# A change to a kernel

A Trainium2 kernel in Tile. Each change is traced through the code before it is run; then its result is given, and at the end why.

## The inputs

From the reference program:

~~~python
D_MODEL = 2048
BATCH = 1
SEQ = 256
DEPTH = 1
DEC_BATCH = 1
DEC_SEQ = 32
PAST_LEN = 128
CHUNK = 64
QBLK = 128
N_MEM = 256
EPS = 1e-6
A_HEADS = 8
A_KV_HEADS = 2
A_HEAD_DIM = 128
A_WIDTH = A_HEADS * A_HEAD_DIM
A_KV_WIDTH = A_KV_HEADS * A_HEAD_DIM
IDX_HEADS = 16
IDX_DIM = 64
TOPK_MAX = 256
IDX_SCALE = (IDX_DIM * IDX_HEADS) ** -0.5
B_WIDTH = 2048
B_HEAD_DIM = 64
B_HEADS = B_WIDTH // B_HEAD_DIM
B_GROUPS = 4
B_HPG = B_HEADS // B_GROUPS
B_STATE = 128
B_CONV = 4
B_CONV_DIM = B_WIDTH + 2 * B_GROUPS * B_STATE
M_HEADS = 4
M_HEAD_DIM = 256
M_WIDTH = M_HEADS * M_HEAD_DIM
N_BRANCH = 3
IN_SPLITS = (A_WIDTH, A_KV_WIDTH, A_KV_WIDTH, IDX_HEADS * IDX_DIM, IDX_DIM, IDX_HEADS, A_WIDTH,
             B_WIDTH, B_CONV_DIM, B_HEADS, M_WIDTH, M_WIDTH, N_BRANCH * D_MODEL)
IN_COLS = sum(IN_SPLITS)
kernel_name = 'dsa_ssd_gated_parallel_streaming_step'
_first_inputs = setup_inputs
_narrow_inputs = setup_inputs
~~~

The reference program's inputs, by name, type and shape:

~~~text
x_prompt: float32 [1, 256, 2048]
x_sample: float32 [1, 32, 2048]
mem_prompt: float32 [1, 256, 2048]
cache_attn_k: float32 [1, 1, 128, 2, 128]
cache_attn_v: float32 [1, 1, 128, 2, 128]
cache_idx_k: float32 [1, 1, 128, 64]
state_conv: float32 [1, 1, 3, 3072]
state_ssm: float32 [1, 1, 32, 64, 128]
cache_mem_k: float32 [1, 1, 256, 4, 256]
cache_mem_v: float32 [1, 1, 256, 4, 256]
norm_in: float32 [1, 2048]
w_in: float32 [1, 2048, 17008]
conv_w: float32 [1, 4, 3072]
conv_b: float32 [1, 3072]
dt_bias: float32 [1, 32]
a_log: float32 [1, 32]
d_skip: float32 [1, 32]
ssm_norm: float32 [1, 2048]
norm_mem: float32 [1, 2048]
w_mem_kv: float32 [1, 2048, 2048]
w_pa: float32 [1, 1024, 2048]
w_pb: float32 [1, 2048, 2048]
w_pm: float32 [1, 1024, 2048]
w_o: float32 [1, 2048, 2048]
norm_final: float32 [2048]
~~~

## The kernel

This version passes the check below.

~~~python
from contextlib import ExitStack
import concourse.bass as bass
import concourse.tile as tile
from concourse import mybir
from concourse._compat import with_exitstack
F32 = mybir.dt.float32
F32R = mybir.dt.float32r
AF = mybir.ActivationFunctionType
OP = mybir.AluOpType
AX = mybir.AxisListType
P = 128
TP = 256
TS = 32
T = TP + TS
EPS = 1e-6
NEG = -1e30
NOADM = -3e38
SENT = -3.4e38
FMAX = 3.4028234663852886e38
COLS = ((0, 128, 128), (128, 256, 128), (256, 288, 32))
N_MQ, N_IQ, N_AK, N_AV, N_AQ, N_MZ, N_XBC, N_G = 8, 8, 2, 2, 8, 8, 24, 16
class Names:
    pass
@with_exitstack
def step_kernel(ctx, tc, ins, outs):
    nc = tc.nc
    V, S, G, PE = nc.vector, nc.scalar, nc.gpsimd, nc.tensor
    PS = bass.MemoryType.PSUM
    const = ctx.enter_context(tc.tile_pool(name="const", bufs=1))
    wpool = ctx.enter_context(tc.tile_pool(name="wpool", bufs=3))
    big = ctx.enter_context(tc.tile_pool(name="big", bufs=1))
    tmp = ctx.enter_context(tc.tile_pool(name="tmp", bufs=6))
    evp = ctx.enter_context(tc.tile_pool(name="evp", bufs=4))
    stp = ctx.enter_context(tc.tile_pool(name="stp", bufs=12))
    psum = ctx.enter_context(tc.tile_pool(name="psum", bufs=3, space=PS))
    dram = ctx.enter_context(tc.tile_pool(name="dram", bufs=1, space=bass.MemoryType.DRAM))
    ctx.enter_context(tc.manual_schedule())
    def ps():
        return psum.tile([P, 512], F32, tag="ps", bufs=3, name="ps")
    def sd():
        return psum.tile([P, 512], F32, tag="sd", bufs=5, name="sd")
    def t2(n=512):
        return tmp.tile([P, n], F32, tag="t2", name="t2")
    def ev(n=T):
        return evp.tile([P, n], F32, tag="ev", name="ev")
    def st(n=8):
        return stp.tile([P, n], F32, tag="st", name="st")
    def slot(tag, shape, dt=F32):
        return big.tile(shape, dt, tag=tag, name=tag)
    def mm(out, lhsT, rhs, start=True, stop=True):
        PE.matmul(out, lhsT, rhs, start=start, stop=stop)
    N = Names()
    N.memraw = slot("A", [P, 16, 256])
    N.memh = slot("B", [P, 16, 256], F32R)
    N.meml = slot("C", [P, 16, 256], F32R)
    N.x = slot("D", [P, 16, T])
    xh = const.tile([P, 16, T], F32R, name="xh", tag="xh")
    xl = const.tile([P, 16, T], F32R, name="xl", tag="xl")
    X = (xh, xl)
    S.preload_act_table_set("natural_log_exp_and_others")
    g_mem = const.tile([P, 16], F32, name="g_mem")
    S.dma_start(g_mem, ins["cols"][:, 0:16])
    nc.sync.dma_start(N.memraw[:, 0:1], ins["memT"][:, 0:1])
    cols = const.tile([P, 272], F32, name="cols")
    g_in, g_ssm, g_fin, d_col = (cols[:, 16 * i:16 * i + 16] for i in range(1, 5))
    cw = cols[:, 80:176].rearrange("p (c i) -> p c i", c=24)
    cbias = cols[:, 176:200]
    cst = cols[:, 200:272].rearrange("p (c i) -> p c i", c=24)
    eps = const.tile([P, 1], F32, name="eps")
    V.memset(eps, EPS)
    ones = const.tile([P, P], F32, name="ones")
    G.memset(ones, 1.0)
    ident = const.tile([P, P], F32, name="ident")
    warm = sd()
    for _ in range(8):
        mm(warm[:, 0:P], ones, ones)
    G.affine_select(ident, ones, pattern=[[1, P]], compare_op=OP.is_equal, fill=0.0, base=0,
                    channel_multiplier=-1)
    tri = const.tile([P, P], F32, name="tri")
    G.affine_select(tri, ones, pattern=[[1, P]], compare_op=OP.is_ge, fill=0.0, base=0,
                    channel_multiplier=-1)
    def rsqrt(v, p, n, size):
        r, u = t2(n), t2(n)
        S.activation(r, p, AF.Ln, scale=1.0 / size, bias=eps)
        V.tensor_scalar(v, p, 1.0 / size, EPS, OP.mult, OP.add)
        S.activation(r, r, AF.Exp, scale=-0.5)
        V.scalar_tensor_tensor(u, r, -0.5, r, OP.mult, OP.mult)
        V.tensor_tensor(u, u, v, OP.mult)
        V.scalar_tensor_tensor(v, u, 1.5, r, OP.add, OP.mult)
    def sumsq(acc, src, first, eng=G):
        if first:
            eng.tensor_tensor(acc, src, src, OP.mult)
        else:
            q = ev(acc.shape[1])
            eng.tensor_tensor(q, src, src, OP.mult)
            eng.tensor_tensor(acc, acc, q, OP.add)
    def split_hi(dst, k, src):
        S.activation(dst[0][:, k], src, AF.Copy)
    def split_lo(dst, k, src):
        V.tensor_tensor(dst[1][:, k], src, dst[0][:, k].bitcast(F32), OP.subtract)
    jobs = []
    conv = []
    state = {"c": 0}
    def strip(halves, mov, evac, n=T):
        box = {}
        for j, ap in enumerate(halves):
            def go(wh, wl, j=j):
                hi, lo = getattr(N, mov) if isinstance(mov, str) else mov
                if j == 0:
                    box["p"] = ps()
                p = box["p"][:, 0:n]
                k0 = 8 * j
                last = j == len(halves) - 1
                for i in range(8):
                    mm(p, wh[:, i], hi[:, k0 + i], j == 0 and i == 0, False)
                    mm(p, wh[:, i], lo[:, k0 + i], False, False)
                for i in range(8):
                    mm(p, wl[:, i], hi[:, k0 + i], False, last and i == 7)
                if last:
                    evac(p)
            jobs.append((ap, [P, 8, P], go))
    def mv_block(c, evac):
        box = {}
        for j in range(8):
            def go(wh, wl, j=j):
                if j == 0:
                    box["p"] = [ps(), ps()]
                for w in (wh, wl):
                    for i in range(2):
                        k = 2 * j + i
                        for m in range(2):
                            p = box["p"][m]
                            a = slice(m * P, m * P + P)
                            mm(p, N.memh[:, k, a], w[:, i], k == 0 and w is wh, k == 15 and w is wl)
                            if w is wh:
                                mm(p, N.meml[:, k, a], w[:, i], False, False)
                if j == 7:
                    evac(box["p"])
            jobs.append((ins["w_mv"][c, j], [P, 2, 512], go))
    def hook(f):
        jobs.append((None, None, f))
    def convert():
        i = state["c"]
        if i >= len(jobs):
            return
        state["c"] += 1
        ap, shape, go = jobs[i]
        if ap is None:
            if shape == "now":
                go()
            else:
                conv.append((None, None, go))
            return convert()
        raw = wpool.tile(shape, F32, tag="wr", name="wr")
        nc.sync.dma_start(raw, ap)
        wh = wpool.tile(shape, F32R, tag="wh", name="wh")
        wl = wpool.tile(shape, F32R, tag="wl", name="wl")
        S.activation(wh, raw, AF.Copy)
        V.tensor_tensor(wl, raw, wh.bitcast(F32), OP.subtract)
        conv.append((wh, wl, go))
    queue, active = [], []
    width = {"n": 2}
    def side(*gens):
        queue.extend(gens)
    chains = []
    clock = {"t": 0}
    def turn(key, gap):
        while clock["t"] < clock.get(key, 0):
            yield
        clock[key] = clock["t"] + gap
    def later(*fs):
        chains.append(list(fs))
    def step():
        clock["t"] += 1
        for c in list(chains):
            c.pop(0)()
            if not c:
                chains.remove(c)
        for e in list(active):
            if e[1] > 0:
                e[1] -= 1
                continue
            try:
                e[1] = (next(e[0]) or 1) - 1
            except StopIteration:
                active.remove(e)
        while queue and len(active) < width["n"]:
            g = queue.pop(0)
            try:
                active.append([g, (next(g) or 1) - 1])
            except StopIteration:
                pass
    done = {}
    def mark(n):
        done[n] = done.get(n, 0) + 1
    def need(n, k=1):
        while done.get(n, 0) < k:
            yield
    def drain():
        while queue or active or chains:
            step()
    def run():
        while conv:
            wh, wl, go = conv.pop(0)
            if wh is None:
                go()
                continue
            convert()
            go(wh, wl)
            step()
    N.mkT = slot("E", [P, 8, 256])
    N.mv = slot("F", [P, 2, 1024])
    N.mr = evp.tile([P, 258], F32, tag="ya", bufs=2, name="mr")
    N.xr = evp.tile([P, T], F32, tag="ya", bufs=2, name="xr")
    def mem_load(k0, n, eng=None):
        (eng or nc.sync).dma_start(N.memraw[:, k0:k0 + n], ins["memT"][:, k0:k0 + n])
    def mem_split(k0, n):
        for k in range(k0, k0 + n):
            g = g_mem[:, k:k + 1]
            S.activation(N.memh[:, k], N.memraw[:, k], AF.Copy, scale=g)
            V.scalar_tensor_tensor(N.meml[:, k], N.memraw[:, k], g, N.memh[:, k].bitcast(F32),
                                   OP.mult, OP.subtract)
    def mem_squares():
        yield 9
        N.macc = t2()
        sq = []
        for i in range(8):
            m = N.memraw[:, 2 * i:2 * i + 2].rearrange("p k t -> p (k t)")
            q = N.macc if i == 0 else t2()
            G.tensor_tensor(q, m, m, OP.mult)
            if i:
                sq.append(q)
            if i % 2:
                yield
                for q in sq:
                    V.tensor_tensor(N.macc, N.macc, q, OP.add)
                sq = []
        V.tensor_tensor(N.macc[:, 0:256], N.macc[:, 0:256], N.macc[:, 256:512], OP.add)
        mark("macc")
    def mem_rstd():
        assert done["macc"]
        p = sd()
        mm(p[:, 0:256], ones, N.macc[:, 0:256])
        for m in range(2):
            mm(p[:, 256 + m:257 + m], N.macc[:, m * P:m * P + P], ones[:, 0:1])
        rsqrt(N.mr, p[:, 0:258], 258, 2048)
    def ev_mk(s):
        def f(p):
            if s < 6:
                S.activation(N.mkT[:, s], p, AF.Copy)
                return
            if s == 6:
                mem_rstd()
                for a in (0, 3):
                    V.tensor_tensor(N.mkT[:, a:a + 3], N.mkT[:, a:a + 3],
                                    N.mr[:, None, 0:256].to_broadcast([P, 3, 256]), OP.mult)
            V.tensor_tensor(N.mkT[:, s], p, N.mr[:, 0:256], OP.mult)
            if s == 7:
                G.dma_start(outs["mem_k"], N.mkT)
        return f
    def mk_rows(k0, nk, box):
        def go(wh, wl):
            if k0 == 0:
                box["p"] = [sd()[:, 0:256] for _ in range(4)]
            for n, (w, m) in enumerate(((wh, N.memh), (wh, N.meml), (wl, N.memh))):
                for s in range(4):
                    for i in range(nk):
                        mm(box["p"][s], w[:, s, i], m[:, k0 + i], k0 == 0 and n == 0 and i == 0,
                           k0 + nk == 16 and n == 2 and i == nk - 1)
            if k0 + nk == 16:
                for s in range(4):
                    ev_mk(s)(box["p"][s])
        a = ins["w_mk"][0:4, k0 // 8, :, k0 % 8:k0 % 8 + nk].rearrange("s p k c -> p s k c")
        jobs.append((a, [P, 4, nk, P], go))
    def ev_mv(c):
        def f(pp):
            for m in range(2):
                S.activation(N.mv[:, m, 512 * c:512 * c + 512], pp[m], AF.Copy, scale=N.mr[:, 256 + m:257 + m])
            G.dma_start(outs["mem_v"][:, :, 512 * c:512 * c + 512], N.mv[:, :, 512 * c:512 * c + 512])
        return f
    def x_norm():
        yield 3
        acc = ev()
        for k in range(0, 16, 2):
            G.dma_start(N.x[:, k:k + 2], ins["xT"][:, k:k + 2])
            if k % 4:
                yield
        yield
        for k in range(16):
            q = acc if k == 0 else ev()
            S.activation(q, N.x[:, k], AF.Square)
            if k:
                G.tensor_tensor(acc, acc, q, OP.add)
            if k % 3 == 2:
                yield
        yield 3
        p = sd()
        mm(p[:, 0:T], ones, acc)
        yield
        rsqrt(N.xr, p[:, 0:T], T, 2048)
        yield
        for k in range(16):
            V.scalar_tensor_tensor(N.x[:, k], N.x[:, k], g_in[:, k:k + 1], N.xr, OP.mult, OP.mult)
            later(lambda k=k: split_hi(X, k, N.x[:, k]), lambda k=k: split_lo(X, k, N.x[:, k]))
            yield
        mark("x")
    ROWS = ((0, 1), (1, 1), (2, 1), (3, 1), (4, 2), (6, 2), (8, 2), (10, 2), (12, 2), (14, 2))
    box = {}
    for k0, nk in ROWS:
        if k0 >= 3:
            jobs.append((None, "now", lambda k0=k0, nk=nk: mem_split(k0, nk)))
        mk_rows(k0, nk, box)
    for s in range(4, 8):
        strip([ins["w_mk"][s, h] for h in range(2)], (N.memh, N.meml), ev_mk(s), 256)
    for c in range(2):
        mv_block(c, ev_mv(c))
    mem_split(0, 1)
    convert()
    mem_load(1, 1)
    mem_split(1, 1)
    convert()
    mem_load(2, 2)
    mem_split(2, 1)
    convert()
    S.dma_start(cols[:, 16:272], ins["cols"][:, 16:272])
    for k in (4, 6):
        mem_load(k, 2)
    for k in (8, 12):
        mem_load(k, 4, G)
    dts = const.tile([P, 64], F32, name="dts")
    dtb, alog = dts[:, 0:32], dts[:, 32:64]
    G.dma_start(dts, bass.AP(tensor=ins["dts"].tensor, offset=ins["dts"].offset, ap=[[0, P], [1, 64]]))
    sel = const.tile([P, P], F32, name="sel")
    side(mem_squares(), x_norm())
    wi = {"s": 0}
    def proj(n_, evac):
        for j in range(n_):
            s = wi["s"]
            wi["s"] += 1
            strip([ins["w_in"][s, h] for h in range(2)], X, lambda p, j=j: evac(j, p))
    off = {"o": 0}
    def cut(w, d=None):
        o = off["o"]
        off["o"] += w
        a = N.am[:, o:o + w]
        return a if d is None else a.rearrange("p (a b) -> p a b", a=d)
    def begin_x():
        drain()
        assert done["x"]
        for c in range(1, 4):
            V.tensor_tensor(sel[:, 0:32], ident[:, 0:32] if c == 1 else sel[:, 0:32],
                            ident[:, 32 * c:32 * c + 32], OP.add)
        for c in range(1, 4):
            V.tensor_copy(sel[:, 32 * c:32 * c + 32], sel[:, 0:32])
        N.mqT = slot("G", [P, 8, T])
        cmem = slot("A", [P, 16, 256])
        G.dma_start(cmem[:, 0:8], ins["cache_mem_k"])
        G.dma_start(cmem[:, 8:16], ins["cache_mem_v"])
        N.cmk = cmem[:, 0:8]
        N.cmv = cmem[:, 8:16].rearrange("p (m a) c -> p m (a c)", m=2)
        N.am = slot("C", [P, 4608])
        N.IK, N.aKT, N.KS = cut(416), cut(2 * T, 2), cut(320, 2)
        N.aVT, N.VP, N.Vc, N.Vn = cut(2 * T, 2), cut(512, 2), cut(256), cut(256)
        N.acc, N.work, N.bias = cut(544), cut(544), cut(544)
        G.dma_start(N.IK[0:64, 256:384], ins["cache_idx_k"])
        G.dma_start(N.IK[64:128, 256:384], ins["cache_idx_k"])
        G.dma_start(N.KS[:, :, 0:128], ins["cache_attn_k"])
        G.dma_start(N.Vc, ins["cache_attn_v"])
    hook(begin_x)
    proj(N_MQ, lambda j, p: S.activation(N.mqT[:, j], p, AF.Copy))
    def softmax(p, c, width_, scale):
        m = st()
        V.tensor_reduce(m[:, 0:c], p.rearrange("p (i k) -> p i k", i=c), AX.X, OP.max, negate=True)
        V.tensor_scalar(m[:, 2:2 + c], m[:, 0:c], scale, None, OP.mult)
        e = t2()[:, 0:c * width_]
        for i in range(c):
            a = slice(i * width_, (i + 1) * width_)
            S.activation(e[:, a], p[:, a], AF.Exp, scale=scale, bias=m[:, 2 + i:3 + i],
                         accum_out=m[:, 4 + i:5 + i])
        V.reciprocal(m[:, 6:6 + c], m[:, 4:4 + c])
        for i in range(c):
            a = slice(i * width_, (i + 1) * width_)
            V.tensor_scalar(e[:, a], e[:, a], m[:, 6 + i:7 + i], None, OP.mult)
        return e
    def m_head(h):
        p = sd()
        for i in range(2):
            for e in range(2):
                mm(p[:, i * 256:i * 256 + 256], N.mqT[:, 2 * h + e, i * P:i * P + P], N.mkT[:, 2 * h + e],
                   e == 0, e == 1)
        yield
        e = softmax(p, 2, 256, 1.0 / 16)
        yield 2
        q = sd()
        for k in range(2):
            for i in range(2):
                PE.transpose(q[:, k * 256 + i * P:k * 256 + i * P + P],
                             e[:, i * 256 + k * P:i * 256 + k * P + P], ident)
        yield
        pt = t2()
        S.activation(pt, q, AF.Copy)
        yield
        o = sd()
        for d in range(2):
            for k in range(2):
                c = h * 256 + d * P
                mm(o[:, d * 256:d * 256 + 256], N.mv[:, k, c:c + P], pt[:, k * 256:k * 256 + 256],
                   k == 0, k == 1)
        yield
        S.activation(N.OTm[:, 2 * h:2 * h + 2, 0:TP], o.rearrange("p (d t) -> p d t", d=2), AF.Copy)
        mark("m")
    def m_sample():
        p = sd()[:, 0:256]
        for h in range(4):
            for e in range(2):
                mm(p[32 * h:32 * h + 32], N.mqT[:, 2 * h + e, TP:T], N.cmk[:, 2 * h + e], e == 0, e == 1)
        yield
        e = softmax(p, 1, 256, 1.0 / 16)
        yield 2
        q = sd()[:, 0:256]
        for k in range(2):
            PE.transpose(q[:, k * P:k * P + P], e[:, k * P:k * P + P], ident)
        yield
        pt = t2()[:, 0:256]
        S.activation(pt, q, AF.Copy)
        yield
        o = sd()
        for h in range(4):
            for d in range(2):
                j = 2 * h + d
                for k in range(2):
                    c = h * 256 + d * P
                    mm(o[:, 32 * j:32 * j + 32], N.cmv[:, k, c:c + P], pt[:, k * P + 32 * h:k * P + 32 * h + 32],
                       k == 0, k == 1)
        yield
        S.activation(N.OTm[:, :, TP:T], o[:, 0:256].rearrange("p (j t) -> p j t", j=8), AF.Copy)
        mark("m")
    def begin_m():
        N.OTm = slot("H", [P, 8, T])
        N.mi = t2(3 * P)
        side(*[m_head(h) for h in range(4)], m_sample())
    hook(begin_m)
    wt = const.tile([P, 3, 64], F32, name="wt")
    ws = const.tile([P, 4], F32, name="ws")
    def misc(j, p):
        S.activation(N.IK[0:64, 0:TP], p[0:64, 0:TP], AF.Copy)
        S.activation(N.IK[0:64, 384:416], p[0:64, TP:T], AF.Copy)
        S.activation(N.mi[64:128, 0:TP], p[64:128, 0:TP], AF.Copy)
        S.activation(N.mi[64:128, TP:TP + P].rearrange("p (a b) -> p a b", a=4),
                     p[64:128, None, TP:T].to_broadcast([64, 4, 32]), AF.Copy)
        G.dma_start(N.IK[64:128, 0:TP], N.IK[0:64, 0:TP])
        G.dma_start(N.IK[64:128, 384:416], N.IK[0:64, 384:416])
        G.dma_start(outs["idx_k"][:, 0:TP], N.IK[0:64, 0:TP])
        G.dma_start(outs["idx_k"][:, TP:T], N.IK[0:64, 384:416])
        side(g_misc())
    dt = const.tile([P, 96], F32, name="dt")
    cum = const.tile([P, 96], F32, name="cum")
    ecE = const.tile([P, 96], F32, name="ecE")
    dde = const.tile([P, 96], F32, name="dde")
    scr = dram.tile([32, T], F32, name="scr")
    def g_misc():
        yield
        p = sd()
        for i in range(3):
            PE.transpose(p[:, 64 * i:64 * i + 64], N.mi[64:128, P * i:P * i + P], ident[64:128, 64:128])
        yield
        S.activation(wt, p[:, 0:192].rearrange("p (i c) -> p i c", i=3), AF.Copy)
        yield
        u, e, z, q, a = (t2(96) for _ in range(5))
        v3 = lambda t: t.rearrange("p (i h) -> p i h", i=3)
        V.tensor_tensor(v3(u), wt[:, :, 32:64], dtb[:, None, :].to_broadcast([P, 3, 32]), OP.add)
        V.tensor_scalar(wt[:, :, 0:16], wt[:, :, 0:16], 1.0 / 32, None, OP.mult)
        for c in range(4):
            V.tensor_copy(ws[32 * c:32 * c + 32], wt[32 * c:32 * c + 32, 2, c:16:4])
        mark("misc")
        V.scalar_tensor_tensor(e, u, -1.0, u, OP.mult, OP.max)
        S.activation(e, e, AF.Exp, scale=-1.0)
        S.activation(a[:, 0:32], alog, AF.Exp)
        yield
        V.tensor_scalar(z, e, 2.0, None, OP.add)
        V.reciprocal(z, z)
        V.tensor_tensor(z, z, e, OP.mult)
        V.tensor_tensor(q, z, z, OP.mult)
        V.tensor_scalar(e, q, 1.0 / 17, None, OP.mult)
        for n in (15, 13, 11, 9, 7, 5, 3):
            V.scalar_tensor_tensor(e, e, 1.0 / n, q, OP.add, OP.mult)
        yield
        V.scalar_tensor_tensor(e, e, 1.0, z, OP.add, OP.mult)
        V.tensor_scalar(u, u, 0.0, None, OP.max)
        V.scalar_tensor_tensor(dt, e, 2.0, u, OP.mult, OP.add)
        V.scalar_tensor_tensor(v3(u), v3(dt), -1.0, a[:, None, 0:32].to_broadcast([P, 3, 32]),
                               OP.mult, OP.mult)
        yield
        p = sd()
        for i, (c0, c1, n) in enumerate(COLS):
            h = slice(32 * i, 32 * i + 32)
            mm(p[0:n, h], tri[0:n, 0:n], u[0:n, h])
            mm(p[:, 96 + 32 * i:128 + 32 * i], ones[0:n], u[0:n, h])
        yield
        V.tensor_copy(cum[:, 0:64], p[:, 0:64])
        V.tensor_copy(cum[0:32, 64:96], p[0:32, 64:96])
        V.tensor_tensor(dde[:, 0:64], p[:, 96:160], cum[:, 0:64], OP.subtract)
        V.tensor_tensor(dde[0:32, 64:96], p[0:32, 160:192], cum[0:32, 64:96], OP.subtract)
        S.activation(ecE, p[:, 96:192], AF.Exp)
        S.activation(dde[:, 0:64], dde[:, 0:64], AF.Exp)
        S.activation(dde[0:32, 64:96], dde[0:32, 64:96], AF.Exp)
        yield
        p = sd()
        for i, (c0, c1, n) in enumerate(COLS):
            PE.transpose(p[0:32, c0:c1], cum[0:n, 32 * i:32 * i + 32], ident[0:n, 0:n])
        yield
        cumT = t2(T)[0:32]
        V.tensor_copy(cumT, p[0:32, 0:T])
        G.dma_start(scr, cumT)
    proj(1, misc)
    def begin_a():
        ia = slot("B", [P, 16, T])
        N.iqT, N.aqT = ia[:, 0:8], ia[:, 8:16]
    hook(begin_a)
    def score(j):
        yield from need("misc")
        ps_ = [sd(), sd()]
        for q, k in ((0, 128), (128, 256)):
            for e in range(2):
                a = slice(64 * e, 64 * e + 64)
                mm(ps_[e][:, q:q + k], N.iqT[a, j, q:q + 128], N.IK[a, 0:k])
        yield
        for e in range(2):
            h = 2 * j + e
            r = t2()[:, 0:384]
            S.activation(r, ps_[e][:, 0:384], AF.Relu)
            for i, a in enumerate((slice(0, 128), slice(128, 384))):
                w = wt[:, i, h:h + 1]
                if h == 0:
                    V.tensor_scalar(N.acc[:, a], r[:, a], w, None, OP.mult)
                else:
                    V.scalar_tensor_tensor(N.acc[:, a], r[:, a], w, N.acc[:, a], OP.mult, OP.add)
        mark("score")
    def score_sample():
        yield from need("score", 8)
        pp = []
        for b in range(2):
            p = sd()
            pp.append(p)
            for r in range(2):
                for c in range(4):
                    h = 4 * (2 * b + r) + c
                    a = slice(64 * (h % 2), 64 * (h % 2) + 64)
                    mm(p[32 * c:32 * c + 32, 160 * r:160 * r + 160], N.iqT[a, h // 2, TP:T], N.IK[a, 256:416])
        yield
        s = N.acc[:, 384:544]
        for b in range(2):
            r_ = t2()[:, 0:320]
            S.activation(r_, pp[b][:, 0:320], AF.Relu)
            for r in range(2):
                w = ws[:, 2 * b + r:2 * b + r + 1]
                q = r_[:, 160 * r:160 * r + 160]
                if b == 0 and r == 0:
                    V.tensor_scalar(N.work[:, 0:160], q, w, None, OP.mult)
                else:
                    V.scalar_tensor_tensor(N.work[:, 0:160], q, w, N.work[:, 0:160], OP.mult, OP.add)
        yield
        p = sd()
        mm(p[:, 0:160], sel, N.work[:, 0:160])
        yield
        V.tensor_copy(s, p[:, 0:160])
        mark("score")
    def select():
        yield from need("score", 9)
        for c in (64, 320):
            V.memset(N.acc[0:64, c:c + 64], NOADM)
        for r in range(8):
            for i, a in enumerate((slice(0, 128), slice(128, 384), slice(384, 544))):
                if i == 2 and r >= 5:
                    continue
                src = N.acc if r == 0 else N.work
                m8 = st()
                V.max(m8, src[:, a])
                V.match_replace(N.work[:, a], m8, src[:, a], SENT)
            yield
        V.tensor_scalar(N.bias, N.work, SENT, NEG, OP.not_equal, OP.mult)
        V.tensor_scalar(N.work, N.acc, -1.0, None, OP.mult)
        V.tensor_tensor(N.work, N.work, N.acc, OP.max)
        V.tensor_scalar(N.work, N.work, FMAX, NEG, OP.is_gt, OP.mult)
        V.tensor_tensor(N.bias, N.bias, N.work, OP.add)
        for c in (64, 320):
            V.memset(N.bias[0:64, c:c + 64], NEG)
        mark("select")
    def ev_iq(j, p):
        S.activation(N.iqT[:, j], p, AF.Copy)
        side(score(j))
        if j == 7:
            side(score_sample(), select())
    proj(N_IQ, ev_iq)
    def ev_ak(j, p):
        S.activation(N.aKT[:, j], p, AF.Copy)
        V.tensor_copy(N.KS[:, j, 128:160], p[:, TP:T])
        if j == 1:
            G.dma_start(outs["attn_k"], N.aKT)
    def g_av():
        yield
        p, q = sd(), sd()
        for i, (c0, c1, n) in enumerate(COLS):
            for j in range(2):
                o = p[:, 256 * i + P * j:256 * i + P * j + P] if i < 2 else q[0:32, P * j:P * j + P]
                PE.transpose(o, N.aVT[:, j, c0:c1], ident)
        yield
        S.activation(N.VP, p.rearrange("p (i c) -> p i c", i=2), AF.Copy)
        V.tensor_copy(N.Vn[0:32], q[0:32, 0:256])
        mark("select")
    def ev_av(j, p):
        S.activation(N.aVT[:, j], p, AF.Copy)
        if j == 1:
            G.dma_start(outs["attn_v"], N.aVT)
            side(g_av())
    proj(N_AK, ev_ak)
    proj(N_AV, ev_av)
    proj(N_AQ, lambda j, p: S.activation(N.aqT[:, j], p, AF.Copy))
    def ev_mz(j, p):
        assert done["m"] == 5
        if j == 0:
            N.ym = (slot("E", [P, 8, T], F32R), slot("F", [P, 8, T], F32R))
        g = ev()
        S.activation(g, p, AF.Silu)
        V.tensor_tensor(g, g, N.OTm[:, j], OP.mult)
        later(lambda: split_hi(N.ym, j, g), lambda: split_lo(N.ym, j, g))
        if j == 4:
            width["n"] = 4
            side(*[a_head(h) for h in range(8)], a_sample(0), a_sample(1))
    proj(N_MZ, ev_mz)
    ASC = 128 ** -0.5
    KEYS = (slice(0, 128), slice(128, 384))
    def a_head(h):
        yield from need("select", 2)
        yield from turn("a", 4)
        kv = h // 4
        p = sd()
        mm(p[:, 0:128], N.aqT[:, h, 0:128], N.aKT[:, kv, 0:128])
        mm(p[:, 128:384], N.aqT[:, h, 128:256], N.aKT[:, kv, 0:256])
        yield
        s = t2()[:, 0:384]
        V.scalar_tensor_tensor(s, p[:, 0:384], ASC, N.bias[:, 0:384], OP.mult, OP.add)
        m = st()
        for i, a in enumerate(KEYS):
            V.tensor_reduce(m[:, i:i + 1], s[:, a], AX.X, OP.max, negate=True)
            S.activation(s[:, a], s[:, a], AF.Exp, bias=m[:, i:i + 1], accum_out=m[:, 2 + i:3 + i])
        yield
        V.reciprocal(m[:, 4:6], m[:, 2:4])
        for i, a in enumerate(KEYS):
            V.tensor_scalar(s[:, a], s[:, a], m[:, 4 + i:5 + i], None, OP.mult)
        yield 2
        q = sd()
        for i in range(3):
            PE.transpose(q[:, P * i:P * i + P], s[:, P * i:P * i + P], ident)
        yield
        pt = t2()[:, 0:384]
        S.activation(pt, q[:, 0:384], AF.Copy)
        yield 2
        o = sd()
        c = slice(P * kv, P * kv + P)
        mm(o[:, 0:128], N.VP[:, 0, c], pt[:, 0:128])
        mm(o[:, 128:256], N.VP[:, 0, c], pt[:, 128:256], True, False)
        mm(o[:, 128:256], N.VP[:, 1, c], pt[:, 256:384], False, True)
        yield
        yield from need("OTa")
        S.activation(N.OTa[:, h, 0:TP], o[:, 0:256], AF.Copy)
    def a_sample(kv):
        yield from need("select", 2)
        yield from turn("a", 4)
        p = sd()[:, 0:160]
        for c in range(4):
            mm(p[32 * c:32 * c + 32], N.aqT[:, 4 * kv + c, TP:T], N.KS[:, kv])
        yield
        s = t2()[:, 0:160]
        V.scalar_tensor_tensor(s, p, ASC, N.bias[:, 384:544], OP.mult, OP.add)
        m = st()
        V.tensor_reduce(m[:, 0:1], s, AX.X, OP.max, negate=True)
        S.activation(s, s, AF.Exp, bias=m[:, 0:1], accum_out=m[:, 1:2])
        yield
        V.reciprocal(m[:, 2:3], m[:, 1:2])
        V.tensor_scalar(s, s, m[:, 2:3], None, OP.mult)
        yield 2
        q = sd()
        PE.transpose(q[:, 0:128], s[:, 0:128], ident)
        PE.transpose(q[0:32, 128:256], s[:, 128:160], ident)
        yield
        pt = t2()[:, 0:256]
        S.activation(pt[:, 0:128], q[:, 0:128], AF.Copy)
        S.activation(pt[0:32, 128:256], q[0:32, 128:256], AF.Copy)
        yield 2
        o = sd()[:, 0:128]
        c = slice(P * kv, P * kv + P)
        mm(o, N.Vc[:, c], pt[:, 0:128], True, False)
        mm(o, N.Vn[0:32, c], pt[0:32, 128:256], False, True)
        yield
        yield from need("OTa")
        S.activation(N.OTa[:, 4 * kv:4 * kv + 4, TP:T], o.rearrange("p (c t) -> p c t", c=4), AF.Copy)
    cso = const.tile([P, 24, 6], F32, name="cso")
    order = list(range(4)) + list(range(16, 24)) + list(range(4, 16))
    def begin_xbc():
        N.OTa = slot("H", [P, 8, T])
        mark("OTa")
        N.xs = slot("D", [P, 16, T])
        N.bc = slot("G", [P, 8, T])
    def ev_xbc(n, p):
        c = order[n]
        u = t2(296)
        G.memset(u[:, 0:3], 0.0)
        G.tensor_copy(u[:, 259:262], cst[:, c])
        S.activation(u[:, 3:259], p[:, 0:TP], AF.Copy)
        S.activation(u[:, 262:294], p[:, TP:T], AF.Copy)
        G.tensor_copy(cso[:, c, 0:3], u[:, 256:259])
        G.tensor_copy(cso[:, c, 3:6], u[:, 291:294])
        y = t2(296)
        V.tensor_scalar(y[:, 0:291], u[:, 0:291], cw[:, c, 0:1], cbias[:, c:c + 1], OP.mult, OP.add)
        for i in (1, 2):
            V.scalar_tensor_tensor(y[:, 0:291], u[:, i:i + 291], cw[:, c, i:i + 1], y[:, 0:291], OP.mult, OP.add)
        d = N.xs[:, c] if c < 16 else N.bc[:, c - 16]
        for a, b, m in ((0, 0, TP), (TP, 259, TS)):
            V.scalar_tensor_tensor(d[:, a:a + m], u[:, b + 3:b + 3 + m], cw[:, c, 3:4], y[:, b:b + m],
                                   OP.mult, OP.add)
        if n % 4 == 3:
            d = N.xs[:, c - 3:c + 1] if c < 16 else N.bc[:, c - 19:c - 15]
            later(lambda: S.activation(d, d, AF.Silu))
        if n == 23:
            G.dma_start(outs["conv"], cso)
    hook(begin_xbc)
    proj(N_XBC, ev_xbc)
    def begin_scan():
        drain()
        N.hh = slot("A", [P, 2, 2048])
        G.dma_start(N.hh[:, 1], ins["state_ssm"])
        xd = slot("B", [P, 4608])
        N.Lt = xd[:, 0:8 * T].rearrange("p (h t) -> p h t", h=8)
        N.xdt = xd[:, 8 * T:8 * T + 1536].rearrange("p (i c) -> p i c", i=3)
        N.ecB = xd[:, 8 * T + 1536:8 * T + 1536 + 640].rearrange("p (j t) -> p j t", j=4)
        N.merged = slot("C", [P, 16, T])
        width["n"] = 1
        side(*[scan(g) for g in range(4)])
    def heads(a):
        return a.rearrange("p (h c) -> p h c", h=8)
    def scan(g):
        hs = slice(512 * g, 512 * g + 512)
        Lt, xdt, ecB, hh, xs = N.Lt, N.xdt, N.ecB, N.hh, N.xs
        B_, C_ = N.bc[:, g], N.bc[:, 4 + g]
        src = scr[0:1]
        def col(t, i, n):
            c = 32 * i + 8 * g
            return t[0:n, c:c + 8, None].to_broadcast([n, 8, 64])
        G.dma_start(Lt, bass.AP(tensor=src.tensor, offset=src.offset + 8 * g * T,
                                ap=[[0, P], [T, 8], [1, T]]))
        for e in range(2):
            G.dma_start(ecB[64 * e:64 * e + 64],
                        bass.AP(tensor=src.tensor, offset=src.offset + (8 * g + e) * T + P,
                                ap=[[0, 64], [2 * T, 4], [1, 160]]))
        pc, pb = sd(), sd()
        for i, (c0, c1, n) in enumerate(COLS):
            mm(pc[0:n, c0:c1], B_[:, c0:c1], C_[:, c0:c1])
        for i, (c0, c1, n) in enumerate(COLS):
            PE.transpose(pb[0:n, P * i:P * i + P], B_[:, c0:c1], ident)
        yield
        cbm, bt = t2(T), t2(384)
        V.tensor_tensor(cbm[:, 0:256].rearrange("p (i t) -> p i t", i=2),
                        pc[:, 0:256].rearrange("p (i t) -> p i t", i=2),
                        tri[:, None, :].to_broadcast([P, 2, P]), OP.mult)
        V.tensor_tensor(cbm[0:32, 256:288], pc[0:32, 256:288], tri[0:32, 0:32], OP.mult)
        S.activation(bt[:, 0:256], pb[:, 0:256], AF.Copy)
        S.activation(bt[0:32, 256:384], pb[0:32, 256:384], AF.Copy)
        yield
        px = []
        for i, (c0, c1, n) in enumerate(COLS):
            p = sd()
            px.append(p)
            for j in range(4):
                PE.transpose(p[0:n, P * j:P * j + P], xs[:, 4 * g + j, c0:c1], ident)
        yield
        def xd(i):
            n = COLS[i][2]
            V.tensor_tensor(heads(xdt[0:n, i]), heads(px[i][0:n]), col(dt, i, n), OP.mult)
        def ddx(i):
            n = COLS[i][2]
            d = t2()
            G.tensor_tensor(heads(d[0:n]), heads(xdt[0:n, i]), col(dde, i, n), OP.mult)
            return d
        def decay(*rs):
            for r in rs:
                for i, (c0, c1, n) in enumerate(COLS):
                    h = 32 * i + 8 * g + r
                    V.tensor_scalar(Lt[0:n, r, c0:c1], Lt[0:n, r, c0:c1], cum[0:n, h:h + 1], 0.0,
                                    OP.subtract, OP.min)
        def mask(eng, r0, r1):
            eng.tensor_tensor(Lt[:, r0:r1, 0:256], Lt[:, r0:r1, 0:256],
                              cbm[:, None, 0:256].to_broadcast([P, r1 - r0, 256]), OP.mult)
        xd(0)
        xd(1)
        yield
        xd(2)
        d = ddx(0)
        decay(0, 1)
        yield
        decay(2, 3)
        S.activation(ecB, ecB, AF.Exp)
        p = sd()
        mm(p, bt[:, 0:128], d)
        yield
        decay(4, 5)
        S.activation(Lt[:, 0:4, 0:256], Lt[:, 0:4, 0:256], AF.Exp)
        S.activation(hh[:, 0, hs], p, AF.Copy)
        yield
        decay(6, 7)
        mask(G, 0, 2)
        yield
        S.activation(Lt[:, 4:8, 0:256], Lt[:, 4:8, 0:256], AF.Exp)
        S.activation(Lt[0:32, :, 256:288], Lt[0:32, :, 256:288], AF.Exp)
        mask(V, 2, 4)
        yield
        mask(V, 4, 6)
        mask(G, 6, 8)
        G.tensor_tensor(Lt[0:32, :, 256:288], Lt[0:32, :, 256:288],
                        cbm[0:32, None, 256:288].to_broadcast([32, 8, 32]), OP.mult)
        yield 2
        po = []
        def out(j):
            p = sd()
            s = 4 * g + j
            po.append(p)
            for i, (c0, c1, n) in enumerate(COLS):
                for e in range(2):
                    r = 2 * j + e
                    mm(p[64 * e:64 * e + 64, c0:c1], xdt[0:n, i, 64 * r:64 * r + 64], Lt[0:n, r, c0:c1])
            cs = slice(P * s, P * s + P)
            mm(p[:, 288:416], hh[:, 0, cs], C_[:, 128:256])
            mm(p[:, 416:448], hh[:, 1, cs], C_[:, 256:288])
        def put(j):
            p, s = po[j], 4 * g + j
            V.scalar_tensor_tensor(xs[:, s], xs[:, s], d_col[:, s:s + 1], p[:, 0:T], OP.mult, OP.add)
            y = ev()[:, 0:160]
            V.tensor_tensor(y, p[:, 288:448], ecB[:, j], OP.mult)
            G.tensor_tensor(xs[:, s, 128:288], xs[:, s, 128:288], y, OP.add)
        out(0)
        out(1)
        yield
        put(0)
        put(1)
        ds = [ddx(1), ddx(2)]
        out(2)
        out(3)
        yield
        put(2)
        put(3)
        pp = []
        for i, n in ((1, 128), (2, 32)):
            p = sd()
            mm(p, bt[0:n, P * i:P * i + P], ds[i - 1][0:n])
            pp.append(p)
        for i, w in ((1, 0), (2, 1)):
            G.tensor_tensor(heads(hh[:, w, hs]), heads(hh[:, w, hs]), col(ecE, i, P), OP.mult)
        yield
        for w in range(2):
            V.tensor_tensor(hh[:, w, hs], hh[:, w, hs], pp[w], OP.add)
        G.dma_start(outs["ssm"][:, :, hs], hh[:, :, hs])
    hook(begin_scan)
    proj(N_G, lambda j, p: S.activation(N.merged[:, j], p, AF.Sigmoid))
    def ev_pm(j):
        def f(p):
            V.tensor_tensor(N.merged[:, j], N.merged[:, j], p, OP.mult)
        return f
    for j in range(16):
        strip([ins["w_pm"][j]], "ym", ev_pm(j))
    def ev_az(j, p):
        if j == 0:
            N.ya = (slot("E", [P, 8, T], F32R), slot("F", [P, 8, T], F32R))
        g = ev()
        S.activation(g, p, AF.Silu)
        V.tensor_tensor(g, g, N.OTa[:, j], OP.mult)
        later(lambda: split_hi(N.ya, j, g), lambda: split_lo(N.ya, j, g))
    proj(8, ev_az)
    def begin_y():
        drain()
        width["n"] = 2
        N.yb = (slot("A", [P, 16, T], F32R), slot("B", [P, 16, T], F32R))
    def y_norm(g, acc):
        xs = N.xs
        yield 2
        p = sd()
        mm(p[:, 0:T], ones, acc)
        yield
        v = ev()
        rsqrt(v, p[:, 0:T], T, 512)
        yield
        for s in range(4 * g, 4 * g + 4):
            V.scalar_tensor_tensor(xs[:, s], xs[:, s], g_ssm[:, s:s + 1], v, OP.mult, OP.mult)
            later(lambda s=s: split_hi(N.yb, s, xs[:, s]), lambda s=s: split_lo(N.yb, s, xs[:, s]))
            yield
    def ev_bz(j, p):
        xs = N.xs
        g = ev()
        S.activation(g, p, AF.Silu)
        G.tensor_tensor(xs[:, j], xs[:, j], g, OP.mult)
        if j % 4 == 0:
            N.yacc = evp.tile([P, T], F32, tag="ya", bufs=2, name="ya")
        sumsq(N.yacc, xs[:, j], j % 4 == 0)
        if j % 4 == 3:
            side(y_norm(j // 4, N.yacc))
    hook(begin_y)
    proj(16, ev_bz)
    def ev_ga(j, p):
        if j == 0:
            N.sa = [slot("G", [P, 8, T]), slot("H", [P, 8, T])]
        S.activation(N.sa[j // 8][:, j % 8], p, AF.Sigmoid)
    proj(N_G, ev_ga)
    def ev_pa(j):
        def f(p):
            a = N.sa[j // 8][:, j % 8]
            V.tensor_tensor(a, a, p, OP.mult)
            G.tensor_tensor(N.merged[:, j], N.merged[:, j], a, OP.add)
        return f
    for j in range(16):
        strip([ins["w_pa"][j]], "ya", ev_pa(j))
    def ev_gb(j, p):
        if j == 0:
            drain()
            N.sb = slot("D", [P, 16, T])
        S.activation(N.sb[:, j], p, AF.Sigmoid)
    proj(N_G, ev_gb)
    def begin_pb():
        N.mg = (const.tile([P, 16, T], F32R, name="mgh", tag="xh"),
                const.tile([P, 16, T], F32R, name="mgl", tag="xl"))
    def ev_pb(j):
        def f(p):
            m = N.merged[:, j]
            V.tensor_tensor(N.sb[:, j], N.sb[:, j], p, OP.mult)
            V.tensor_tensor(m, m, N.sb[:, j], OP.add)
            if j < 15:
                later(lambda: split_hi(N.mg, j, m), lambda: split_lo(N.mg, j, m))
            else:
                split_hi(N.mg, j, m)
                split_lo(N.mg, j, m)
        return f
    hook(begin_pb)
    for j in range(16):
        strip([ins["w_pb"][j, h] for h in range(2)], "yb", ev_pb(j))
    POOLED = (2, 6, 9, 12, 14)
    def begin_o():
        S.preload_act_table_set("natural_log_exp_and_others")
        N.x2 = slot("A", [P, 16, T])
        N.facc = evp.tile([P, T], F32, tag="ya", bufs=2, name="ya")
        N.res = [slot("G", [P, 8, T]), slot("H", [P, 8, T])]
        for i in range(2):
            G.dma_start(N.res[i], ins["xT"][:, 8 * i:8 * i + 8])
    def ev_o(j):
        def f(p):
            V.tensor_tensor(N.x2[:, j], p, N.res[j // 8][:, j % 8], OP.add)
            if j < 15:
                sumsq(N.facc, N.x2[:, j], j == 0)
                if j in POOLED:
                    G.tensor_scalar(N.x2[:, j], N.x2[:, j], g_fin[:, j:j + 1], None, OP.mult)
                return
            q, v, x2 = ev(), ev(), N.x2
            V.tensor_tensor(q, x2[:, j], x2[:, j], OP.mult)
            p = sd()
            mm(p[:, 0:T], ones, N.facc, True, False)
            mm(p[:, 0:T], ones, q, False, True)
            rsqrt(v, p[:, 0:T], T, 2048)
            for k in range(16):
                if k in POOLED:
                    G.tensor_tensor(x2[:, k], x2[:, k], v, OP.mult)
                else:
                    V.scalar_tensor_tensor(x2[:, k], x2[:, k], g_fin[:, k:k + 1], v, OP.mult, OP.mult)
                if k == 0 or k % 2:
                    a = slice(max(k - 1, 1) if k else 0, k + 1)
                    (nc.sync if k % 4 == 1 else S).dma_start(outs["y"][:, a], x2[:, a])
        return f
    hook(begin_o)
    for j in range(16):
        strip([ins["w_o"][j, h] for h in range(2)], "mg", ev_o(j))
    run()
_COLS = {}
_o = 0
for _n, _w in (("a_q", 1024), ("a_k", 256), ("a_v", 256), ("i_q", 1024), ("i_k", 64), ("i_w", 16),
               ("a_z", 1024), ("b_z", 2048), ("b_xbc", 3072), ("b_dt", 32), ("m_q", 1024),
               ("m_z", 1024), ("g_a", 2048), ("g_b", 2048), ("g_m", 2048)):
    _COLS[_n] = (_o, _o + _w)
    _o += _w
def kernel(**inputs):
    import numpy as np
    import concourse.bacc as bacc
    from concourse.bass_utils import run_bass_kernel_spmd
    a = {n: np.ascontiguousarray(v) for n, v in inputs.items()}
    def strips(w):
        k, n = w.shape
        return w.reshape(k // 1024, 8, P, n // P, P).transpose(3, 0, 2, 1, 4)
    def chan(t):
        return t.reshape(t.shape[0], -1, P).transpose(2, 1, 0)
    def col(v):
        return v.reshape(-1, P).T
    w_in = a["w_in"][0]
    def c(n):
        return w_in[:, _COLS[n][0]:_COLS[n][1]]
    xbc = c("b_xbc")
    order = [c("m_q"), c("i_k"), c("i_w"), np.zeros((2048, 16), np.float32), c("b_dt"), c("i_q"),
             c("a_k"), c("a_v"), c("a_q"), c("m_z"), xbc[:, 0:512], xbc[:, 2048:3072],
             xbc[:, 512:2048], c("g_m"), c("a_z"), c("b_z"), c("g_a"), c("g_b")]
    kv = a["w_mem_kv"][0]
    lay = {
        "xT": chan(np.concatenate([a["x_prompt"][0], a["x_sample"][0]], 0)),
        "memT": chan(a["mem_prompt"][0]),
        "w_in": strips(np.concatenate(order, 1)),
        "w_mk": strips(kv[:, 0:1024]),
        "w_mv": kv[:, 1024:2048].reshape(8, 2, P, 2, 512).transpose(3, 0, 2, 1, 4),
        "w_pa": strips(a["w_pa"][0])[:, 0],
        "w_pm": strips(a["w_pm"][0])[:, 0],
        "w_pb": strips(a["w_pb"][0]),
        "w_o": strips(a["w_o"][0]),
        "cols": np.concatenate([
            col(a["norm_mem"][0]), col(a["norm_in"][0]), col(a["ssm_norm"][0]), col(a["norm_final"]),
            col(np.repeat(a["d_skip"][0], 64)),
            a["conv_w"][0].reshape(4, 24, P).transpose(2, 1, 0).reshape(P, 96), col(a["conv_b"][0]),
            a["state_conv"][0, 0].reshape(3, 24, P).transpose(2, 1, 0).reshape(P, 72)], 1),
        "dts": np.concatenate([a["dt_bias"][0], a["a_log"][0]]),
        "cache_attn_k": a["cache_attn_k"][0, 0].transpose(2, 1, 0),
        "cache_attn_v": a["cache_attn_v"][0, 0].reshape(P, 256),
        "cache_idx_k": a["cache_idx_k"][0, 0].T,
        "cache_mem_k": chan(a["cache_mem_k"][0, 0].reshape(256, 1024)),
        "cache_mem_v": a["cache_mem_v"][0, 0].reshape(2, P, 4, 256).transpose(1, 0, 2, 3).reshape(P, 8, 256),
        "state_ssm": a["state_ssm"][0, 0].reshape(2048, P).T,
    }
    outs = {
        "y": [P, 16, T], "mem_k": [P, 8, 256], "mem_v": [P, 2, 1024], "idx_k": [64, T],
        "attn_k": [P, 2, T], "attn_v": [P, 2, T], "conv": [P, 24, 6], "ssm": [P, 2, 2048],
    }
    nc = bacc.Bacc("TRN2", target_bir_lowering=False, num_devices=1)
    arrays, ia, oa = {}, {}, {}
    for n, v in lay.items():
        v = np.ascontiguousarray(v)
        arrays["in_" + n] = v
        ia[n] = nc.dram_tensor("in_" + n, v.shape, mybir.dt.from_np(v.dtype), kind="ExternalInput").ap()
    for n, s in outs.items():
        oa[n] = nc.dram_tensor("out_" + n, s, F32, kind="ExternalOutput").ap()
    with tile.TileContext(nc) as tc:
        step_kernel(tc, ia, oa)
    r = run_bass_kernel_spmd(nc, [arrays], core_ids=[0]).results[0]
    o = {n: np.asarray(r["out_" + n]) for n in outs}
    def tok(t):
        return t.transpose(2, 1, 0).reshape(t.shape[2], -1)
    y = tok(o["y"])
    ak = tok(o["attn_k"]).reshape(T, 2, P)
    av = tok(o["attn_v"]).reshape(T, 2, P)
    ik = o["idx_k"].T
    cv = o["conv"].transpose(2, 1, 0).reshape(6, 3072)
    hs = o["ssm"].transpose(1, 2, 0).reshape(2, 32, 64, P)
    mk = tok(o["mem_k"]).reshape(256, 4, 256)
    mv = o["mem_v"].transpose(1, 0, 2).reshape(256, 4, 256)
    got = (y[None, :TP], y[None, TP:], ak[None, None, :TP], av[None, None, :TP], ik[None, None, :TP],
           cv[None, None, 0:3], hs[None, None, 0], mk[None, None], mv[None, None],
           ak[None, None, TP:], av[None, None, TP:], ik[None, None, TP:], cv[None, None, 3:6],
           hs[None, None, 1])
    return tuple(np.ascontiguousarray(t) for t in got)
~~~

## The check

Each version is built for the chip and then run in the instruction-level simulator with its race detector on. The run must end, and the outputs must be finite and agree with the reference within bounds. A version can fail by a data race, a semaphore race, a deadlock, NaN or inf, wrong values, a read of memory that it has not written, or a refusal by the build. The simulator fills memory that was never written with NaN and refuses most reads of bytes that still belong to an earlier tile. Tile gives a tile its slot at its first write; tiles of one tag take their slots in the order in which the code first writes them, while other ready work may be reordered; a deadlock over slots is found when the kernel is built.

## Change 1, to the kernel above

~~~diff
--- before.py
+++ after.py
@@ -72,7 +72,7 @@
     G.memset(ones, 1.0)
     ident = const.tile([P, P], F32, name="ident")
     warm = sd()
-    for _ in range(8):
+    for _ in range(10):
         mm(warm[:, 0:P], ones, ones)
     G.affine_select(ident, ones, pattern=[[1, P]], compare_op=OP.is_equal, fill=0.0, base=0,
                     channel_multiplier=-1)
@@ -221,16 +221,19 @@
             V.scalar_tensor_tensor(N.meml[:, k], N.memraw[:, k], g, N.memh[:, k].bitcast(F32),
                                    OP.mult, OP.subtract)
     def mem_squares():
-        yield 9
+        yield 7
         N.macc = t2()
         sq = []
         for i in range(8):
-            m = N.memraw[:, 2 * i:2 * i + 2].rearrange("p k t -> p (k t)")
+            m = N.memraw[:, 14 - 2 * i:16 - 2 * i].rearrange("p k t -> p (k t)")
             q = N.macc if i == 0 else t2()
             G.tensor_tensor(q, m, m, OP.mult)
+            if i == 0:
+                for k in range(0, 16, 4):
+                    G.dma_start(N.x[:, k:k + 4], ins["xT"][:, k:k + 4])
             if i:
                 sq.append(q)
-            if i % 2:
+            if i % 4 == 3:
                 yield
                 for q in sq:
                     V.tensor_tensor(N.macc, N.macc, q, OP.add)
@@ -279,13 +282,8 @@
             G.dma_start(outs["mem_v"][:, :, 512 * c:512 * c + 512], N.mv[:, :, 512 * c:512 * c + 512])
         return f
     def x_norm():
-        yield 3
+        yield from need("macc")
         acc = ev()
-        for k in range(0, 16, 2):
-            G.dma_start(N.x[:, k:k + 2], ins["xT"][:, k:k + 2])
-            if k % 4:
-                yield
-        yield
         for k in range(16):
             q = acc if k == 0 else ev()
             S.activation(q, N.x[:, k], AF.Square)
@@ -293,7 +291,7 @@
                 G.tensor_tensor(acc, acc, q, OP.add)
             if k % 3 == 2:
                 yield
-        yield 3
+        yield 2
         p = sd()
         mm(p[:, 0:T], ones, acc)
         yield
@@ -308,7 +306,7 @@
     box = {}
     for k0, nk in ROWS:
         if k0 >= 3:
-            jobs.append((None, "now", lambda k0=k0, nk=nk: mem_split(k0, nk)))
+            jobs.append((None, "now", lambda k0=k0, nk=nk: (mem_load(k0, nk), mem_split(k0, nk))))
         mk_rows(k0, nk, box)
     for s in range(4, 8):
         strip([ins["w_mk"][s, h] for h in range(2)], (N.memh, N.meml), ev_mk(s), 256)
@@ -319,14 +317,10 @@
     mem_load(1, 1)
     mem_split(1, 1)
     convert()
-    mem_load(2, 2)
+    mem_load(2, 1)
     mem_split(2, 1)
     convert()
     S.dma_start(cols[:, 16:272], ins["cols"][:, 16:272])
-    for k in (4, 6):
-        mem_load(k, 2)
-    for k in (8, 12):
-        mem_load(k, 4, G)
     dts = const.tile([P, 64], F32, name="dts")
     dtb, alog = dts[:, 0:32], dts[:, 32:64]
     G.dma_start(dts, bass.AP(tensor=ins["dts"].tensor, offset=ins["dts"].offset, ap=[[0, P], [1, 64]]))
~~~

### Trace

1. Hunks in order.
- The warm-up loop goes from 8 to 10 matmuls into the same `warm` PSUM tile (tag "sd").
- `mem_squares`: the delay goes from 9 to 7, pairs of `N.memraw` are read from the top down, four G DMAs fill `N.x`, and the yields come at i = 3 and 7 (tag "t2").
- `x_norm`: it waits on the mark "macc", its own `N.x` loads are gone, and the later delay goes from 3 to 2.
- The "now" jobs call `mem_load` before `mem_split`. The upfront loads of rows 4 to 15 are removed, and `mem_load(2, 2)` becomes `(2, 1)`.

2. Warm loop. Ten `mm(warm[:, 0:P], ones, ones)` each run with start=True and stop=True into 128 columns of one bank. `G.memset(ones, 1.0)` is the only producer they wait on. Nothing reads `warm`, so its slot is freed after the last matmul on PE. The four `sd()` tiles of `mk_rows` use the other four of five slots. Two more of the same instruction leave slots and banks as they were.

3. Is every row of `memraw` still loaded, and before its split? Row 0 is loaded near the top. Row 1 comes from `mem_load(1, 1)` and row 2 from `mem_load(2, 1)`. The jobs with `k0 >= 3` load 3, then 4-5, 6-7, 8-9, 10-11, 12-13 and 14-15. That covers all sixteen rows once. Each lambda builds the tuple `(mem_load(k0, nk), mem_split(k0, nk))`, which Python evaluates left to right, so the load is traced before the S and V reads and the dependency is a read after a write. The three `convert()` calls before `run()` take rows 0, 1 and 2, which have no "now" job. Row 3 is the first inside `run()`, and its load is there.

4. When is each load traced? In iteration n of `run()`, `convert()` comes first, then `go`, then `step()`. Iteration 1 loads row 3, iteration 2 loads 4-5, iteration 4 loads 8-9, and iteration 7 loads 14-15. The matmuls for row 3 come in iteration 4, well after its split.

5. Does `mem_squares` read rows 14-15 before their load is traced? It now starts at the last pair: i = 0 takes `14 - 0:16 - 0`. At step 1 the generator is started and returns 7, so its counter is `7 - 1 = 6`. Steps 2 to 7 bring it to 0, and step 8 resumes it. Step 8 ends iteration 8, one whole iteration after the load of 14-15. The margin is one step, and it is enough. Then i = 3 reads 8:10, i = 4 reads 6:8 and i = 7 reads 0:2, all loaded and inside 16 rows.

6. Slots of "t2", six of them. At step 8 `N.macc`, q1, q2 and q3 are written on G, and the generator yields. At step 9 V adds q1 to q3, then G writes q4 to q7. With `N.macc` held, q4 and q5 fill the six, q6 needs q1 released and q7 needs q2 released. Those releases follow V adds already traced, which wait only on G writes and V adds traced earlier still. Could V be held before those adds by something on G? Its earlier work, the `eps` memset aside, is the `wl` and `meml` subtractions, fed by sync DMAs, S and PE; none of it waits for q4 or later. At step 10 V adds q4 to q7, folds the halves and marks "macc". No cycle is formed.

7. Does `assert done["macc"]` in `mem_rstd` hold? It is called at s == 6. Ten row jobs come first, then two halves each for s = 4, 5 and 6, so its `go` is in iteration 16. The mark comes at step 10, so the assertion holds. Its `rsqrt` takes two more "t2" tiles beside `N.macc`, three of six.

8. Who writes `N.x` before `x_norm` reads it? At step 8, under `if i == 0:`, four DMAs with k = 0, 4, 8, 12 cover all sixteen chunks. `x_norm` is started at step 1 and polls `need("macc")`. At step 10 `mem_squares` is earlier in `active` and marks, then `x_norm` goes on in the same pass, which walks a copy of the list. Its `S.activation(q, N.x[:, k], AF.Square)` is thus traced after all four DMAs. The Trainium skill's DMA page says data has landed only at the full semaphore count; this read is an ordinary tile dependency, so that wait is generated rather than assumed from queue order.

9. Can S and G now block each other? G runs the first multiply, the x DMAs and the other squares. The multiply needs rows 14-15 from sync. Before that load, sync may wait for a "wr" slot freed by earlier S and V conversions, none of which needs G's squares. S's Square waits for the x DMAs, which precede it. With four "ev" slots, `acc` stays and a later q waits for G's earlier add; that add needs an earlier Square only. G's DMA of `mem_k` comes at iteration 18, while the adds end at step 15, so it does not sit in front of them.

10. Steps of `x_norm`: squares at 10 to 15, then `yield 2` resumes at 17 with the matmul on `acc`, `rsqrt` at 18, and the sixteen normalised chunks from 19 through 34. The final mark is made at step 35. There are 34 weight jobs before `begin_x` (10 + 8 + 16), so the mark is not yet set when that hook is popped. Does `assert done["x"]` fail? `drain()` stands before it and steps until `active` and `chains` are empty, so the mark and the last `split_lo` are traced first. The weights converted ahead wait for matmuls of iterations 32 to 34, already traced, so the drain waits on no later PE work.

11. PSUM "sd" at that time: the four `mk_rows` tiles are evacuated in iteration 10. `mem_rstd` takes one in iteration 16 and `x_norm` one at step 17, two of five. The slot "A" reuse by `cmem` comes in `begin_x`, after every `memraw` reader, including the squares at steps 8 and 9.

12. Values. The squares are summed in reverse pair order, an fp32 rounding difference only. All eight pairs enter once: pair 0 as `N.macc`, three adds at step 9 and four at step 10. The sum over x still includes `acc` and fifteen adds.

13. Weighing. No fault was met. The riskiest new access is the read of `N.memraw[:, 14:16]` at step 8; it is closed by `yield 7` against the load in iteration 7. The second is `N.x`, closed by `yield from need("macc")`. The forecast is a pass, with the remaining doubt in slot timing when the kernel is built.

Verdict before the run: it passes the check (chance of passing: 93 in 100).

### Result

The version passed the check.

## Why change 1 passed

A near version read memory that it had not written, or went out of bounds:

~~~text
RuntimeError: Attempt to read data for sbuf tensor A_80 (id: 6) accessed memory that's uninitialized
~~~

From that version to this one:

~~~diff
--- before.py
+++ after.py
@@ -222,5 +222,5 @@
                                    OP.mult, OP.subtract)
     def mem_squares():
-        yield 4
+        yield 7
         N.macc = t2()
         sq = []
@@ -230,9 +230,9 @@
             G.tensor_tensor(q, m, m, OP.mult)
             if i == 0:
-                for k in range(0, 16, 2):
-                    G.dma_start(N.x[:, k:k + 2], ins["xT"][:, k:k + 2])
+                for k in range(0, 16, 4):
+                    G.dma_start(N.x[:, k:k + 4], ins["xT"][:, k:k + 4])
             if i:
                 sq.append(q)
-            if i % 2:
+            if i % 4 == 3:
                 yield
                 for q in sq:
~~~

The change makes `mem_squares` start at the last pair, `N.memraw[:, 14 - 2 * i:16 - 2 * i]`, while the "now" jobs load `memraw` just in time. Three `convert()` calls before `run()` take rows 0, 1 and 2. Iteration 1 then loads row 3, iteration 2 rows 4-5, and so on to iteration 7, which loads rows 14-15.

The generator is started in step 1. With `yield 7` its counter is 6, steps 2 to 7 bring it to 0, and step 8 resumes it, one iteration after that load. Tile then sees a write before the read and generates the wait.

The near version has `yield 4`: counter 3, resumed at step 5. By then iteration 5 has loaded only up to rows 10-11, so the first `G.tensor_tensor(q, m, m, OP.mult)` is traced ahead of the load of 14-15. The message names tensor `A_80`, and `memraw` is `slot("A", ...)`. That multiply is the likely reader, since the message does not name the instruction.

The deciding rule comes from the code and the message: a read traced before its writer has nothing to wait for, and the simulator refuses the unwritten bytes. The near version on a chip: not run.

The trace in hindsight. The forecast was right. Step 5 decided it: counter 6, resumption at step 8, load of rows 14-15 in iteration 7. The recount agrees, and the near version's failure at `yield 4` confirms that this count is the guard. The rest also recounts: "macc" marked at step 10 and needed in iteration 16, squares of x at steps 10 to 15, the mark "x" at step 35 against 34 weight jobs, with `drain()` between. The pass settles the doubt about slot timing when the kernel is built, as far as the build and simulator go.

To carry over. When loads are moved into a just-in-time job list and a delayed generator reads the buffer from its far end, count the step at which the generator resumes against the iteration that traces the last load.
